# A change to a kernel

A Trainium2 kernel in Tile. Each change is traced through the code before it is run; then its result is given, and at the end why.

## The inputs

From the reference program:

~~~python
D_MODEL = 2048
BATCH = 1
SEQ = 256
DEPTH = 2
N_A_LAYERS = DEPTH // 2
N_B_LAYERS = DEPTH - N_A_LAYERS
RWKV_HEAD_DIM = 64
RWKV_HEADS = D_MODEL // RWKV_HEAD_DIM
DECAY_LORA = max(32, int(round(1.8 * D_MODEL ** 0.5 / 32)) * 32)
AAA_LORA = max(32, int(round(1.8 * D_MODEL ** 0.5 / 32)) * 32)
GATE_LORA = max(32, int(round(0.6 * D_MODEL ** 0.8 / 32)) * 32)
N_MIX = 6
GN_EPS = 64e-5
L2_EPS = 1e-12
HEAD_DIM = 64
N_Q_HEADS = D_MODEL // HEAD_DIM
N_KV_HEADS = max(1, N_Q_HEADS // 8)
Q_PER_KV = N_Q_HEADS // N_KV_HEADS
WINDOW = 128
BLOCK = 128
ROPE_THETA = 10000.0
D_FF = 4 * D_MODEL
RMS_EPS = 1e-6
kernel_name = "yoco_rwkv7_swa_sink_hybrid"
_drawn_inputs = setup_inputs
def setup_inputs(seed: int = 0) -> dict:
    key = jax.random.key(seed)
    ks = list(jax.random.split(key, 40))
    f32 = jnp.float32
    nxt = lambda: ks.pop()
    nrm = lambda shape, scale: jax.random.normal(nxt(), shape, f32) * scale
    D, nA, nB = D_MODEL, N_A_LAYERS, N_B_LAYERS
    H, N = RWKV_HEADS, RWKV_HEAD_DIM
    return {
        "x": nrm((BATCH, SEQ, D), 1.0),
        "a_norm": 1.0 + nrm((nA, D), 0.02),
        "a_mix": jax.random.uniform(nxt(), (nA, N_MIX, D), f32),
        "a_w_rkv": nrm((nA, 3, D, D), D ** -0.5),
        "a_w0": jax.random.uniform(nxt(), (nA, D), f32, -6.0, 0.0),
        "a_w1": nrm((nA, D, DECAY_LORA), D ** -0.5),
        "a_w2": nrm((nA, DECAY_LORA, D), 0.1 * DECAY_LORA ** -0.5),
        "a_a0": nrm((nA, D), 0.5),
        "a_a1": nrm((nA, D, AAA_LORA), D ** -0.5),
        "a_a2": nrm((nA, AAA_LORA, D), 0.1 * AAA_LORA ** -0.5),
        "a_g1": nrm((nA, D, GATE_LORA), D ** -0.5),
        "a_g2": nrm((nA, GATE_LORA, D), GATE_LORA ** -0.5),
        "a_k_k": 0.85 + nrm((nA, D), 0.05),
        "a_k_a": 1.0 + nrm((nA, D), 0.05),
        "a_r_k": nrm((nA, H, N), 0.1),
        "a_ln_x_w": 1.0 + nrm((nA, D), 0.02),
        "a_ln_x_b": nrm((nA, D), 0.02),
        "a_w_out": nrm((nA, D, D), D ** -0.5),
        "mlp_norm": 1.0 + nrm((DEPTH, D), 0.02),
        "mlp_w_up": nrm((DEPTH, D, D_FF), D ** -0.5),
        "mlp_w_down": nrm((DEPTH, D_FF, D), D_FF ** -0.5),
        "kv_norm": 1.0 + nrm((D,), 0.02),
        "w_kv": nrm((D, 2 * N_KV_HEADS * HEAD_DIM), D ** -0.5),
        "k_norm": 1.0 + nrm((HEAD_DIM,), 0.02),
        "b_norm": 1.0 + nrm((nB, D), 0.02),
        "b_w_q": nrm((nB, D, N_Q_HEADS * HEAD_DIM), D ** -0.5),
        "b_q_norm": 1.0 + nrm((nB, HEAD_DIM), 0.02),
        "b_sinks": nrm((nB, N_Q_HEADS), 0.5),
        "b_w_o": nrm((nB, N_Q_HEADS * HEAD_DIM, D), (N_Q_HEADS * HEAD_DIM) ** -0.5),
    }
def setup_inputs(seed=0):
    import zlib
    import numpy as np
    out = dict(_drawn_inputs(seed))
    spreads = {}
    factors = {'a_norm': 2.826,
     'a_w1': 8.0,
     'a_w2': 8.0,
     'a_k_k': 2.78,
     'a_ln_x_w': 5.281,
     'a_ln_x_b': 5.145,
     'kv_norm': 8.0,
     'k_norm': 8.0,
     'b_norm': 8.0,
     'b_q_norm': 8.0,
     'b_sinks': 64.0}
    for name, (base, spread) in spreads.items():
        noise = np.random.default_rng([zlib.crc32(name.encode()), seed]).standard_normal(out[name].shape)
        drawn = base * np.exp(spread * noise) if base else spread * noise
        out[name] = __import__('jax').numpy.asarray(drawn.astype(out[name].dtype))
    for name, factor in factors.items():
        out[name] = (out[name] * factor).astype(out[name].dtype)
    return out
~~~

## The kernel

This version passes the check below. Parts that the changes do not touch are left out, as marked.

~~~python
import math
from collections import deque
from itertools import chain
from contextlib import ExitStack
import numpy as np
import concourse.bass as bass
import concourse.tile as tile
from concourse import mybir
F32 = mybir.dt.float32
F32R = mybir.dt.float32r
AF = mybir.ActivationFunctionType
ALU = mybir.AluOpType
AX = mybir.AxisListType
P = 128
T = 256
D = 2048
KT = D // P
NPAIR = 16
NCH = 4
FF = 8192
RMS_EPS = 1e-6
GN_EPS = 64e-5
EM = math.exp(-0.5)
NXA, NXB = 32, 16
F1 = (5.0, 0.7, 3.0, 2.5, 3.0)
FM = 1.4
FS = 1.3
SIDE = 0.6
LW = 17.0
LP = 4.5
M0 = 17
SUB = 12
PH, PR = 6, (5, 8)
PG = 4
PB = dict(acc=2, ps=2, mg=2, y=1, gn=1)
WB = dict(rv=3, bt=2, st=2, sv=2, ta=2, sq=2, ei=2, nr=2, mk=1, iv=1)
VECS = ["a_norm", "mix0", "mix1", "mix2", "mix3", "mix4", "mix5", "w0", "a0", "k_k", "k_a", "r_k",
        "ln_w", "ln_b", "mlp_norm0", "kv_norm", "b_norm", "mlp_norm1"]
VI = {n: i for i, n in enumerate(VECS)}
def _consts():
    c = {}
    p = np.arange(P)
    c["ident"] = np.eye(P)
    c["hsel"] = p[:, None] // 64 == np.arange(2)[None, :]
# ... lines 45 to 69 left out
def _pack(c):
    at, parts, off = {}, [], 0
    for k, v in c.items():
        v = np.asarray(v, np.float32)
        at[k] = (off, v.shape[1])
        off += v.shape[1]
        parts.append(v)
    return np.ascontiguousarray(np.concatenate(parts, axis=1)), at
CST, CAT = _consts()
CST2, CAT2 = _consts2()
S1W = 7 * T + 68
BKW = 9 * 64
def s1_views(x):
    def c3(a, w=64):
        return x[:, a:a + NCH * w].rearrange("p (c t) -> p c t", c=NCH)
    o = 2 * T + BKW
    return c3(0), c3(T), x[:, 2 * T:o], x[:, o:o + T], c3(o + T, 65), c3(o + 2 * T + 4)
def bk_b(bk):
    return bk[:, 64:].rearrange("p (c a t) -> p c a t", c=NCH, a=2)[:, :, 0, :]
def bk_k(bk, h):
    sl = slice(64 * h, 64 * h + 64)
    return bk[sl, 64 * (1 - h):64 * (9 - h)].rearrange("p (c a t) -> p c a t", c=NCH, a=2)[:, :, 1 - h, :]
def bk_both(bk, h, c):
    a = 64 * (2 * c + 1 - h)
    return bk[64 * h:64 * h + 64, a:a + 128]
class K:
    def __init__(self, tc, d, out, stop=None, dbg=None):
        self.tc, self.nc, self.d, self.out, self.stop, self.dbg = tc, tc.nc, d, out, stop, dbg or {}
    def c(self, name):
        o, w = CAT[name]
        return self.cst[:, o:o + w]
    def c2(self, name):
        o, w = CAT2[name]
        return self.cst2[:, o:o + w]
    def vec(self, name, kt):
        i = VI[name] * KT + kt
        return self.par[:, i:i + 1]
    def xlt(self, name, dt=F32R, tag="xa"):
        shape = [P, 2, T] if dt == F32R else [P, 512]
        return self.xl.tile(shape, dt, tag=tag, bufs=NXA if tag == "xa" else NXB, name=name)
    def t2(self, tag, name):
        return self.wk.tile([P, 512], F32, tag=tag, bufs=WB[tag], name=name)
    def ps(self, name, tag="ps"):
        return self.pp.tile([P, 512], F32, tag=tag, bufs=PB[tag], name=name)
    def acc(self, name):
        self.nacc += 1
        return self.ps(name, self.acc_tags[self.nacc % len(self.acc_tags)])
    def split(self, raw, q, name):
        return self.high_low(raw[q // 2][:, (q % 2) * 512:(q % 2 + 1) * 512], name)
    def high_low(self, src, name):
        nc = self.nc
        k, n = src.shape
        wh = self.wsp.tile([P, 512], F32R, tag="wh", name=f"wh_{name}")[:k, :n]
        wl = self.wsp.tile([P, 512], F32R, tag="wl", name=f"wl_{name}")[:k, :n]
        nc.scalar.activation(wh, src, AF.Copy)
        nc.vector.tensor_tensor(wl, src, wh.bitcast(F32), ALU.subtract)
        return wh, wl
    def load(self, src, name):
        raws = []
        for a in range(0, src.shape[1], 1024):
            b = min(a + 1024, src.shape[1])
            raw = self.wraw.tile([P, 1024], F32, tag="raw", name=f"raw_{name}_{a}")
            self.nc.sync.dma_start(raw[:, :b - a], src[:, a:b])
            raws.append(raw)
        return raws
    def gemm_c(self, src, xt, name):
        nc = self.nc
        raw = self.load(src.rearrange("p k c -> p (k c)"), name)
        ps = self.acc(f"ps_{name}")
# ... lines 139 to 150 left out
    def gemm_t(self, srcs, xt, name, evac):
# ... lines 152 to 154 left out
        def part(t, kb, wh, wl):
            tt = slice(t * P, (t + 1) * P)
            nc.tensor.matmul(pss[t], xt[kb][:, 0, tt], wh, start=(kb == 0), stop=False)
            nc.tensor.matmul(pss[t], xt[kb][:, 1, tt], wh, start=False, stop=False)
            nc.tensor.matmul(pss[t], xt[kb][:, 0, tt], wl, start=False, stop=(kb == nk - 1))
        todo = []
        for g, src in enumerate(srcs):
            raw = self.load(src.rearrange("p k c -> p (k c)"), f"{name}_{g}")
            for q in range(4):
                kb = 4 * g + q
                todo.append((kb, *self.split(raw, q, f"{name}_{g}_{q}")))
                if kb != nk - 2:
                    with self.tc.manual_schedule(engines={mybir.EngineType.PE}):
# ... lines 168 to 173 left out
    def rsqrt(self, v, n, name):
        y = self.sm.tile([P, n], F32, tag=f"ry{n}", bufs=2, name=f"y_{name}")
        self.nc.gpsimd.tensor_tensor(y, v, self.mhalf[:, :n], ALU.pow)
        return y
    def rstd(self, h, name, vector=False):
        nc = self.nc
        ss = self.sm.tile([P, 2, 4], F32, tag="ss", name=f"ss_{name}")
        for n in range(4):
            for t in range(2):
                on_v = vector and (n + t) % 2 == 0
                if vector:
                    junk = self.t2("sv" if on_v else "ei", f"junk_{name}{t}{n}")
                else:
                    junk = self.sm.tile([P, 512], mybir.dt.bfloat16, tag="junk", name=f"junk_{name}{t}{n}")
# ... lines 188 to 192 left out
        v = self.sm.tile([P, 2], F32, tag="ssv", name=f"v_{name}")
# ... lines 194 to 196 left out
    def rstd_row(self, rs, name):
        nc = self.nc
        ps = self.ps(f"rb_{name}")
        for t in range(2):
            dg = self.sm.tile([P, P], F32, tag="dg", name=f"dg_{name}{t}")
            nc.vector.tensor_scalar(dg, self.c("ident"), rs[:, t:t + 1], None, ALU.mult)
            nc.tensor.matmul(ps[:, t * P:(t + 1) * P], self.ones, dg, start=True, stop=True)
        rb = self.sm.tile([P, T], F32, tag="rb", name=f"rbs_{name}")
        nc.scalar.activation(rb, ps[:, :T], AF.Copy)
        return rb
    def xT(self, h, gains, name, tags, banks=("ps",)):
        res = [[] for _ in gains]
        for g in range(KT // 2):
            self.xT_part(g, h, gains, name, tags, banks, res)
        return res
    def xT_part(self, g, h, gains, name, tags, banks, res):
        nc = self.nc
        ps = self.ps(f"xT_{name}{g}", banks[g % len(banks)])
# ... lines 215 to 219 left out
        for jj in range(2):
            kt = 2 * g + jj
            src = ps[:, jj * T:(jj + 1) * T]
            for i, gn in enumerate(gains):
                x = self.xlt(f"x_{name}{i}_{kt}", F32R, tags[i][kt // 8])
                nc.scalar.activation(x[:, 0, :], src, AF.Copy, scale=self.vec(gn, kt))
                nc.vector.scalar_tensor_tensor(x[:, 1, :], src, self.vec(gn, kt), x[:, 0, :].bitcast(F32),
                                               ALU.mult, ALU.subtract)
                res[i].append(x)
    def run(self):
        tc, nc, d = self.tc, self.nc, self.d
        with ExitStack() as es:
            self.cp = es.enter_context(tc.tile_pool(name="cp", bufs=1))
            self.xl = es.enter_context(tc.tile_pool(name="xl", bufs=1))
            self.wraw = es.enter_context(tc.tile_pool(name="wraw", bufs=4))
            self.wsp = es.enter_context(tc.tile_pool(name="wsp", bufs=3))
            self.cst = self.cp.tile([P, CST.shape[1]], F32, name="cst")
            self.par = self.cp.tile([P, len(VECS) * KT], F32, name="par")
            self.ones = self.cp.tile([P, P], F32, name="ones")
            self.load_h0 = self.load_h("x", (nc.sync, nc.sync))
            nc.sync.dma_start(self.cst, d["cst"])
            nc.sync.dma_start(self.par, d["par"])
            nc.vector.memset(self.ones, 1.0)
            self.mhalf = self.cp.tile([P, 8], F32, name="mhalf")
            h = None
            nc.vector.memset(self.mhalf, -0.5)
            self.pp = es.enter_context(tc.tile_pool(name="pp", bufs=1, space=bass.MemoryType.PSUM))
            self.nacc = 0
            for stop, accs, part in (("rwkv", ("acc",), self.rwkv_in_order),
# ... lines 249 to 252 left out
                with tc.tile_pool(name=f"sm{stop}", bufs=1) as self.sm:
# ... lines 254 to 257 left out
    def store(self, h):
        for t in range(2):
            for n in range(4):
                self.nc.sync.dma_start(self.out[t * P:(t + 1) * P, n * 512:(n + 1) * 512], h[t][n])
    def load_h(self, name, eng):
        h = [[None] * 4 for _ in range(2)]
        for n in range(4):
            for t in range(2):
                h[t][n] = self.xlt(f"{name}{t}{n}", F32)
                eng[t].dma_start(h[t][n], self.d["x"][t * P:(t + 1) * P, n * 512:(n + 1) * 512])
        return h
    def rwkv_in_order(self, h):
        with self.tc.manual_schedule(engines={mybir.EngineType.PE}):
            return self.rwkv()
    def fill(self, us):
        self.due = max(self.due, -2.0) + us
        while self.due > 0 and self.queue:
            c = next(self.queue[0], None)
            if c is None:
                self.queue.popleft()
            else:
                self.due -= c
                self.sdue += c
            while self.sdue > SIDE and self.side:
                self.side.popleft()()
                self.sdue -= SIDE
        if not self.queue:
            self.due = 0.0
    def drain(self, gen):
        for _ in gen:
            pass
    def product(self, src, xt, name, done, bank="acc"):
        nc = self.nc
        src = src.rearrange("p k c -> p (k c)")
        ps = self.ps(f"ps_{name}", bank)
        for q in range(4):
            if q % 2 == 0:
                raw = self.load(src[:, 512 * q:512 * q + 1024], f"{name}_{q}")
            wh, wl = self.split(raw, q % 2, f"{name}_{q}")
            for j in range(4):
                kt = 4 * q + j
                nc.tensor.matmul(ps, wh[:, j * P:(j + 1) * P], xt[kt].rearrange("p a t -> p (a t)"),
                                 start=(kt == 0), stop=False, skip_group_check=True)
                nc.tensor.matmul(ps[:, :T], wl[:, j * P:(j + 1) * P], xt[kt][:, 0, :],
                                 start=False, stop=(kt == KT - 1), skip_group_check=True)
                if kt == KT - 1:
                    done(ps)
                yield 0.32
    def rwkv(self):
        tc, nc, d = self.tc, self.nc, self.d
        with ExitStack() as es:
            wk = es.enter_context(tc.tile_pool(name="wk", bufs=1))
            dr = es.enter_context(tc.tile_pool(name="dr", bufs=1, space=bass.MemoryType.DRAM))
            self.wk = wk
            self.queue, self.due, self.ob = deque(), 0.0, {}
            self.side, self.sdue = deque(), 0.0
            self.sp = [dr.tile([2, P, S1W - T], F32, name=f"sp{c}") for c in range(NPAIR // 2)]
            self.za = [dr.tile([64, 32, 64], F32, name=f"za{i}") for i in range(2)]
            self.zx = [dr.tile([4, 32, 32, 64], F32, name=f"zx{i}") for i in range(2)]
            hv = self.cp.tile([P, 4 * KT], F32, name="hv")
            def pv(name):
                i = VI[name] * KT
                return self.par[:, i:i + KT]
# ... lines 321 to 325 left out
            self.bones = self.cp.tile([P, P], F32R, name="bones")
# ... lines 327 to 329 left out
            gm = self.cp.tile([P, 2 * KT], F32, name="gm")
            nc.vector.tensor_tensor(gm[:, KT:], pv("a_norm"), pv("mix1"), ALU.mult)
            nc.vector.tensor_tensor(gm[:, :KT], pv("a_norm"), gm[:, KT:], ALU.subtract)
            dgx, dgs = self.t2("sq", "dgx"), []
            for t in range(2):
                dgs.append(dgx[:, t * P:(t + 1) * P])
                nc.vector.tensor_scalar(dgs[t], self.c("ident"), rs[:, t:t + 1], None, ALU.mult)
            xn = [None] * KT
            xps = [None] * (KT // 2)
            def transposes(g):
                xps[g] = ps = self.ps(f"xT{g}", ("ps", "ps", "y", "gn")[g % 4])
                for jj in range(2):
                    kt = 2 * g + jj
                    for t in range(2):
                        nc.tensor.matmul(ps[:, jj * T + t * P:jj * T + (t + 1) * P],
                                         x[t][kt // 4][:, (kt % 4) * P:(kt % 4 + 1) * P], dgs[t], start=True, stop=True)
            for g in range(4):
                transposes(g)
            def lerp(i, kt, dst):
                nc.vector.scalar_tensor_tensor(dst, xn[kt][:, T:], self.vec(f"mix{i}", kt), xn[kt][:, :T],
                                               ALU.mult, ALU.add)
            def lerp_pool(i, kt, dst):
                nc.scalar.activation(dst, xn[kt][:, T:], AF.Copy, scale=self.vec(f"mix{i}", kt))
                nc.gpsimd.tensor_tensor(dst, dst, xn[kt][:, :T], ALU.add)
            def lerp_hl(i, nm, kt, f):
                lf = wk.tile([P, T], F32, tag="lf", bufs=3, name=f"lf{nm}{kt}")
                f(i, kt, lf)
                o = self.xlt(f"l{nm}{kt}")
                nc.scalar.activation(o[:, 0, :], lf, AF.Copy)
                nc.vector.tensor_tensor(o[:, 1, :], lf, o[:, 0, :].bitcast(F32), ALU.subtract)
                return o
            def key_done(s):
                ks = self.t2("rv", f"k_{s}").rearrange("p (j t) -> p j t", j=2)
                return ks, [lambda ps, j=j: self.join(ks[:, j], ps, f"k{2 * s + j}") for j in range(2)]
            xk = [None] * KT
            kss = {}
            first = []
            for s in range(2):
                kss[s], done = key_done(s)
                for j in range(2):
                    first.append(self.product(d["wrkv"][1, 2 * s + j], xk, f"k{2 * s + j}", done[j], ("acc", "mg")[s]))
            def lora1(i, wname, m, nm, bank, lf_, tags, lfs=None, raw=None):
                per = KT if raw else 1024 // m // 4 * 4
# ... lines 373 to 376 left out
                for kt in range(KT):
                    if kt % per == 0 and per < KT:
                        raw = self.load(d[wname][:, kt:kt + per, :].rearrange("p k c -> p (k c)"), f"{nm}{kt}")[0]
                    for k in range(kt, min(kt + 4, KT)):
                        if k not in lfs:
                            lfs[k] = self.t2(tags[k % len(tags)], f"lf{nm}{k}")[:, :T]
                            lf_(i, k, lfs[k])
                    lf = lfs[kt]
                    o = (kt % per) * m
                    for (a, b), ps in zip(groups, pss):
                        nc.tensor.matmul(ps[:b - a], raw[:, o + a:o + b], lf, start=(kt == 0 and a == 0),
                                         stop=(kt == KT - 1), skip_group_check=True)
                    if kt == KT - 1:
                        lora_out[nm] = pss
                    yield 0.43 * len(groups)
            lora_out = {}
            self.hwa = [wk.tile([96, 2, T], F32R, name=f"hwa{i}") for i in range(2)]
            low = [wk.tile([P, S1W], F32, tag="S1", bufs=2, name=f"low_{n}")[:, :KT * 96] for n in ("w1", "a1")]
            loras = (lora1(3, "w1", 96, "w1", "ps", lerp_pool, ("st", "bt"), raw=low[0]),
                     lora1(4, "a1", 96, "a1", "ps", lerp, ("sv", "mk"), raw=low[1]))
            def lora_block(n):
                for _ in range(n):
                    for gen in loras:
                        next(gen)
            def first_lerp(i, kt, dst):
                src = xps[kt // 2][:, (kt % 2) * T:(kt % 2 + 1) * T]
                nc.scalar.activation(dst, src, AF.Copy, scale=gm[:, kt:kt + 1])
                nc.vector.scalar_tensor_tensor(dst[:, 1:], src[:, :T - 1], gm[:, KT + kt:KT + kt + 1], dst[:, 1:],
                                               ALU.mult, ALU.add)
            for q in range(4):
                for kt in range(4 * q, 4 * q + 4):
                    xk[kt] = lerp_hl(1, "k", kt, first_lerp)
                    xn[kt] = self.xlt(f"xn{kt}", F32, "xb")
                    src = xps[kt // 2][:, (kt % 2) * T:(kt % 2 + 1) * T]
                    nc.scalar.activation(xn[kt][:, :T], src, AF.Copy, scale=self.vec("a_norm", kt))
                    nc.gpsimd.tensor_tensor(xn[kt][:, T + 1:], xn[kt][:, :T - 1], xn[kt][:, 1:T], ALU.subtract)
                    nc.gpsimd.tensor_scalar(xn[kt][:, T:T + 1], xn[kt][:, 0:1], -1.0, None, ALU.mult)
                if q < 2:
                    transposes(2 * q + 4)
                    transposes(2 * q + 5)
                if q == 3:
                    lora_block(4)
                for gen in first:
                    for j in range(4):
                        next(gen)
                if q == 0:
                    for w, n in zip(low, ("w1", "a1")):
                        nc.sync.dma_start(w, d[n].rearrange("p k c -> p (k c)"))
            for gen in first:
                self.drain(gen)
            lora_block(12)
            for gen in loras:
                self.drain(gen)
            hwa = self.pair2("sv", "hwa")[:96]
            nc.scalar.activation(hwa[:, 0], lora_out["w1"][0][:96], AF.Tanh)
            nc.scalar.activation(hwa[:, 1], lora_out["a1"][0][:96], AF.Copy)
            nc.scalar.activation(self.hwa[0], hwa, AF.Copy)
            nc.vector.tensor_tensor(self.hwa[1], hwa, self.hwa[0].bitcast(F32), ALU.subtract)
            lfg, gt = {}, {}
            def lerp_g(kt):
                if kt % 2 == 0:
                    gt[kt // 2] = self.xlt(f"lg{kt // 2}", F32)
                lfg[kt] = gt[kt // 2][:, kt % 2 * T:kt % 2 * T + T]
                lerp_pool(5, kt, lfg[kt])
            def g_lora():
                yield from lora1(5, "g1", 256, "g1", "acc", None, (), lfg)
                sg = self.pair2("rv", "sg")
                for j, gp in enumerate(lora_out["g1"]):
                    nc.scalar.activation(sg[:, j, :], gp, AF.Tanh, scale=0.5)
                nc.vector.tensor_scalar(sg, sg, 0.5, 0.5, ALU.mult, ALU.add)
                self.sg = [wk.tile([P, 2, T], F32R, name=f"sg{i}") for i in range(2)]
                nc.scalar.activation(self.sg[0], sg, AF.Copy)
                nc.vector.tensor_tensor(self.sg[1], sg, self.sg[0].bitcast(F32), ALU.subtract)
            def take(gen, n):
                for _ in range(n):
                    c = next(gen, None)
                    if c is None:
                        return
                    yield c
            gl = g_lora()
            zero = self.t2("ei", "zero")
            tc.keep_in_program_order(nc.gpsimd.memset(zero, 0.0))
            for z in self.zx:
                for q in range(4):
                    nc.sync.dma_start(z.rearrange("b r q t -> (b r q t)").rearrange("(a p t) -> a p t", a=4, p=P)[q], zero)
            xr, xv = [None] * KT, [None] * KT
            rvs = {}
            def rv_product(p, i):
                if p not in rvs:
                    rvs[p] = self.t2("rv", f"rv{p}")
                dst = rvs[p][:, :T] if i == 0 else rvs[p][:, T:]
                nm = ("r", "v")[i // 2]
                yield from self.product(d["wrkv"][i, p], (xr, xv)[i // 2], f"{nm}{p}",
                                        lambda ps: self.join(dst, ps, f"{nm}{p}"))
            side = self.key_low(0)
            ats = {}
            merge = chain.from_iterable(self.merges(c, ats) for c in range(8))
            def step(i):
                if 4 * s + i >= M0:
                    next(merge)
            for s in range(8):
                if s < 6:
                    kss[s + 2], done = key_done(s + 2)
                    for j in range(2):
                        self.queue.append(self.product(d["wrkv"][1, 2 * s + 4 + j], xk, f"k{2 * s + 4 + j}", done[j]))
                else:
                    self.queue.append(rv_product(s - 6, 0))
                    self.queue.append(take(gl, (8, 9)[s - 6]))
                if s == 2:
                    for kt in range(KT):
                        self.side.append(lambda kt=kt: xr.__setitem__(kt, lerp_hl(0, "r", kt, lerp)))
                if s == 6:
                    for kt in range(KT):
                        self.side.append(lambda kt=kt: lerp_g(kt))
                    for kt in range(4):
                        self.side.popleft()()
                    for kt in range(KT):
                        self.side.append(lambda kt=kt: xv.__setitem__(kt, lerp_hl(2, "v", kt, lerp_pool)))
                ks = kss.pop(s)
                side2 = self.key_norm(2 * s, ks, side)
                self.fill(F1[0])
# ... lines 498 to 508 left out
                    side = self.key_low(2 * s + 2)
                self.fill(F1[3])
                step(2)
                self.fill(F1[4])
                step(3)
                self.fill(100.0)
                if s % 2:
                    with tc.high_priority():
                        sub = self.substitute(s // 2)
                        next(sub)
                        if s == 7:
                            self.drain(sub)
            stream = deque([(0, 2), (1, 2)] + [(p, i) for p in range(2, NPAIR) for i in (0, 2)])
            zs = []
            h = [[None] * 4 for _ in range(2)]
            ready = set()
            def products():
                while stream:
                    p, i = stream.popleft()
                    yield from rv_product(p, i)
                    if i == 2:
                        ready.add(p)
            def need(p):
                while p not in ready:
                    next(gp, None)
            gp = products()
            self.queue.append(gp)
            def merge_steps(n):
                for _ in range(n):
                    next(merge)
                    self.fill(FM)
            while self.side:
# ... lines 541 to 543 left out
            st = {0: self.prep_load(0)}
            for _ in self.prep(0, rvs[0], st[0]):
                self.fill(1.0)
            wo = {}
            w0, w1 = self.out_part("wout", 0, zs, wo, "acc"), self.out_part("wout", 1, zs, wo, "ps")
            def start(w):
                self.queue.append(take(w, 28))
                yield 0.0
            for p in range(NPAIR):
                if p in (1, 2):
                    merge_steps(4)
                if p == 13:
                    self.queue.append(take(w0, 28))
                extra = deque([(2, self.bonus(p, rvs[p], st[p]))])
                if p > 0:
                    pe = self.post_pe(p - 1, post, zs)
                    extra += [(PH - PG, pe), (PH, pe)]
                if p + 1 < NPAIR:
                    st[p + 1] = self.prep_load(p + 1)
                    need(p + 1)
                    pr = self.prep(p + 1, rvs[p + 1], st[p + 1])
                    extra += [(k, pr) for k in PR]
                left = len(stream) * 5.1 + LW
                extra = deque(sorted(extra, key=lambda e: e[0]))
                if p == NPAIR - 1:
                    extra.insert(1, (2, start(w1)))
                hop = [0]
                target = (left / (NPAIR - p) + LP) / 11
                def hopf():
                    hop[0] += 1
                    t = target
                    while extra and extra[0][0] <= hop[0]:
                        g = extra.popleft()[1]
                        t -= next(g, 0.0)
                    if t > 0:
                        self.fill(t)
# ... lines 580 to 583 left out
            self.fill(100.0)
            self.drain(self.post_pe(NPAIR - 1, post, zs))
            for _ in range(2):
                for w in (w0, w1):
                    self.drain(take(w, 2))
            def evac_n(n):
                def evac(t, ps):
                    xr = self.t2("rv", f"xr{t}{n}")
                    nc.scalar.dma_start(xr, d["x"][t * P:(t + 1) * P, n * 512:(n + 1) * 512])
                    h[t][n] = self.xlt(f"h{t}{n}", F32, "xa")
                    nc.vector.tensor_tensor(h[t][n], xr, ps, ALU.add)
                return evac
            for n in range(2):
# ... lines 597 to 600 left out
            for n in range(2, 4):
                w = self.out_part("wout", n, zs, wo, ("acc", "mg")[n % 2])
                for i in range(32):
                    next(w)
                    if i % 8 == 7 and i // 8 < (4, 2)[n - 2]:
                        self.xT_part(next(g0), h, ["mlp_norm0"], "m0", [("xa", "xa")], ("ps", "ps", "y", "gn"), self.xt0)
                for t in range(2):
# ... lines 608 to 611 left out
    def out_part(self, w, n, zs, out, bank):
# ... lines 613 to 615 left out
        for g in range(4):
            raw = self.load(d[w][g, n].rearrange("p k c -> p (k c)"), f"{w}{n}_{g}")
            for q in range(4):
                kb = 4 * g + q
                wh, wl = self.split(raw, q, f"{w}{n}_{g}_{q}")
                while len(zs) <= kb:
                    yield 100.0
                for t in range(2):
                    tt = slice(t * P, (t + 1) * P)
                    nc.tensor.matmul(pss[t], zs[kb][:, 0, tt], wh, start=(kb == 0), stop=False)
                    nc.tensor.matmul(pss[t], zs[kb][:, 1, tt], wh, start=False, stop=False)
                    nc.tensor.matmul(pss[t], zs[kb][:, 0, tt], wl, start=False, stop=(kb == KT - 1))
                    yield 0.64
    def three(self, out, w, x, start, stop):
        for i, (a, b) in enumerate(((0, 0), (0, 1), (1, 0))):
            self.nc.tensor.matmul(out, w[a], x[b], start=(start and i == 0), stop=(stop and i == 2))
    def join(self, dst, ps, name):
        nc = self.nc
        lo = self.wk.tile([P, T], F32, tag="lo", bufs=1, name=f"lo_{name}")
        nc.scalar.activation(lo, ps[:, T:], AF.Copy)
        nc.vector.tensor_tensor(dst, ps[:, :T], lo, ALU.add)
    def pair2(self, tag, name):
        return self.t2(tag, name).rearrange("p (j t) -> p j t", j=2)
    def key_low(self, p):
        nc, d, wk = self.nc, self.d, self.wk
        J = range(2)
        pd = wk.tile([P, 2, NCH, 65], F32, tag="pd", bufs=1, name=f"pd{p}")
        nc.gpsimd.memset(pd[:, :, :, 0:1], 0.0)
        ta = self.pair2("ta", f"ta{p}")
        raw = self.wraw.tile([P, 1024], F32, tag="raw", name=f"raw_wa{p}")[:96, :512]
        nc.sync.dma_start(raw.rearrange("k (q x) -> k q x", q=2), d["wa2"][p:p + 2].rearrange("q k a c -> k q (a c)"))
        w = self.high_low(raw, f"wa{p}")
        for j in J:
            q = p + j
            ps = self.ps(f"wa{q}")
            for a in range(2):
                o = (2 * j + a) * P
                self.three(ps[:, a * T:a * T + T], [x[:, o:o + P] for x in w], [x[:, a] for x in self.hwa], True, True)
            nc.scalar.activation(pd[:, j, :, 1:], self.c4(ps[:, :T]), AF.Tanh, bias=self.hv[:, q:q + 1], scale=0.5)
            nc.scalar.activation(ta[:, j], ps[:, T:], AF.Tanh, bias=self.hv[:, 16 + q:17 + q], scale=0.5)
        nc.vector.tensor_scalar(pd[:, :, :, 1:], pd[:, :, :, 1:], 1.0, None, ALU.add)
        for j in J:
            x = pd[:, j].rearrange("p c t -> p (c t)")
            nc.vector.tensor_tensor_scan(x, self.c("scan"), x, 0.0, ALU.mult, ALU.add)
        return pd, ta
    def c4(self, x):
        return x.rearrange("p (c t) -> p c t", c=NCH)
    def key_norm(self, p, k, side):
        nc = self.nc
        J = range(2)
# ... lines 666 to 675 left out
        v8 = self.sm.tile([P, 8], F32, tag="v8", bufs=2, name=f"v8_{p}")
        nc.vector.tensor_scalar(v8, pn[:, :8], 1e-24, None, ALU.max)
        rn = self.rsqrt(v8, 8, f"kn{p}")
        R = self.t2("nr", f"R{p}").rearrange("p (a h e) -> p a h e", a=4, h=2)
        nc.scalar.activation(R.rearrange("p a h e -> p (a h) e"), rn.unsqueeze(2).broadcast_to([P, 8, 64]), AF.Copy,
                             scale=-1.0)
        S1 = [self.wk.tile([P, S1W], F32, tag="S1", bufs=2, name=f"S1_{p + j}") for j in J]
        V = [s1_views(x) for x in S1]
# ... lines 684 to 696 left out
    def key_mid(self, p, k, side):
        nc = self.nc
        J = range(2)
        R, S1, V, ta, Ei, sq = side
# ... lines 701 to 709 left out
        for j in J:
            _, A, BK, kp, E, _ = V[j]
            nc.gpsimd.tensor_tensor(A, self.c4(kk[:, j]), E[:, :, 0:64], ALU.mult)
            nc.vector.scalar_tensor_tensor(bk_b(BK), self.c4(u[:, j]), -0.5, self.c4(Ei[:, j]), ALU.mult, ALU.mult)
            nc.sync.dma_start(self.sp[p // 2][j, :, :S1W - 2 * T], S1[j][:, T:S1W - T])
        return V
    def key_high(self, p, V, ats):
        nc, wk = self.nc, self.wk
        H = [slice(0, 64), slice(64, 128)]
        for j in range(2):
            q = p + j
            _, A, BK, _, _, _ = V[j]
# ... lines 722 to 725 left out
            AT = wk.tile([P, NCH, 64], F32, tag="t1", bufs=10, name=f"AT{q}")
            nc.vector.tensor_tensor(AT, ps, self.c("strict").unsqueeze(1).broadcast_to([P, NCH, 64]), ALU.mult)
            za = self.za[(q // 4) % 2]
            for h in range(2):
                a = h * 16 + (q % 4) * 4
                with self.tc.high_priority():
                    nc.sync.dma_start(za[:, a:a + 4, :], AT[H[h]])
            ats[q] = AT
    def substitute(self, g):
# ... lines 735 to 737 left out
        blk = [slice(32 * b, 32 * b + 32) for b in range(4)]
        iv = [self.t2("ei", f"iv0{g}"), self.t2("iv", f"iv1{g}")]
        At, pr, Vf, Uf = [x[:, a:a + T] for x in iv for a in (0, T)]
        At, U, V = [x.rearrange("p (s t) -> p s t", s=16) for x in (At, Uf, Vf)]
        for b in range(4):
            nc.sync.dma_start(At[blk[b]], za[sub[b], :, sub[b]].rearrange("s q t -> q s t"))
        nc.gpsimd.memset(Uf, 0.0)
        nc.gpsimd.memset(Uf[:, 0:256:17], 1.0)
        for t in range(1, 16):
            yield
            q = pr[:, :t * t].rearrange("p (j s) -> p j s", j=t)
            nc.vector.tensor_tensor(q, U[:, :t, :t], At[:, :t, t].unsqueeze(1).broadcast_to([P, t, t]), ALU.mult)
            nc.vector.tensor_reduce(U[:, :t, t], q, AX.X, ALU.add)
        yield
        nc.vector.tensor_copy(V, U.rearrange("p s t -> p t s"))
        for b in range(4):
            nc.sync.dma_start(zx[b, :, :, sub[b]].rearrange("r q t -> q r t"),
                              iv[1][blk[b]].rearrange("p (r t) -> p r t", t=16))
    def merges(self, c, ats):
        nc = self.nc
        H = [slice(0, 64), slice(64, 128)]
        lo, hi = [[slice(64 * h + a, 64 * h + a + 32) for h in range(2)] for a in (0, 32)]
        A, B = slice(0, 32), slice(32, 64)
        full = slice(0, 64)
        g, i0 = c // 2, c % 2 * 2
        def two(tag, nm):
            x = self.t2(tag, f"{nm}{c}")
            return x, x.rearrange("p (i c t) -> p i c t", i=2, c=NCH)
        tx, ty = ("st", "bt") if c < 5 else ("sq", "nr")
        X, XT = two(tx, "X"), two(ty, "XT")
        for a, x in enumerate((X, XT)):
            z = self.zx[g % 2][:, 16 * a:16 * a + 16].rearrange("b s (h j) t -> h b s (j t)", h=2)
            for h in range(2):
                with self.tc.high_priority():
                    nc.sync.dma_start(x[0][H[h]], z[h, :, :, 256 * i0:256 * i0 + 512])
        off = two("mk", "mk")[1]
        at = [ats[2 * c + i] for i in range(2)]
        for i in range(2):
            nc.gpsimd.tensor_tensor(off[:, i], ats[2 * c + i],
                                    self.c("off16").unsqueeze(1).broadcast_to([P, NCH, 64]), ALU.mult)
        def mm(nm, po, k, L, m, R, n):
            ps = self.ps(f"{nm}{c}", "mg").rearrange("p (i c t) -> p i c t", i=2, c=NCH)
            for i in range(2):
                for j in range(NCH):
                    for h in range(2):
                        nc.tensor.matmul(ps[po[h], i, j, n], L[i][k[h], j, m], R[k[h], i, j, n], start=True, stop=True)
            return ps
        def each(x):
            return [x[:, i] for i in range(2)]
        X = X[1]
        Q, Qv = two("sv", "Q")
        nc.scalar.activation(Qv, mm("p16_", H, H, each(off), full, X, full), AF.Copy)
        yield 1.3
        ps = mm("x16_", lo, lo, each(XT[1]), A, Qv, A)
        ps2 = mm("xt16_", H, H, each(Qv), full, XT[1], full)
        for h in range(2):
            nc.vector.tensor_tensor(X[lo[h], :, :, A], ps[lo[h], :, :, A], X[lo[h], :, :, A], ALU.add)
        nc.vector.tensor_tensor(XT[1], ps2, XT[1], ALU.add)
        yield 2.0
        ps = mm("p32_", hi, lo, at, B, X, A)
        Qv = two("sv", "Q32")[1]
        for h in range(2):
            nc.scalar.activation(Qv[hi[h], :, :, A], ps[hi[h], :, :, A], AF.Copy)
        yield 0.7
        ps = mm("xt32_", lo, hi, each(Qv), A, XT[1], B)
        nc.scalar.activation(XT[1][lo[0], :, :, B], ps[lo[0], :, :, B], AF.Copy)
        nc.vector.tensor_copy(XT[1][lo[1], :, :, B], ps[lo[1], :, :, B])
        nc.sync.dma_start(self.sp[c][:, :, S1W - 2 * T:].rearrange("i p t -> p i t"),
                          XT[0].rearrange("p (i t) -> p i t", i=2))
        yield 0.7
    def prep_load(self, p):
        S1 = self.wk.tile([P, S1W], F32, tag="S1", bufs=2, name=f"S1b_{p}")
        self.nc.sync.dma_start(S1[:, T:], self.sp[p // 2][p % 2])
        return {"S1": S1}
    def prep(self, p, rv, st):
        nc, wk = self.nc, self.wk
        S1 = st["S1"]
        R, A, BK, kp, E, XT = s1_views(S1)
        RA = S1[:, :2 * T].rearrange("p (a c t) -> p c a t", a=2, c=NCH)
        H = [slice(0, 64), slice(64, 128)]
        r, v = rv[:, :T], rv[:, T:]
        nc.vector.tensor_tensor(R, self.c4(r), E[:, :, 1:], ALU.mult)
        SC = [[None] * NCH for _ in range(2)]
# ... lines 821 to 826 left out
        for a in (0, 2):
            for h in range(2):
                x = wk.tile([P, 2, P], F32, tag="t1", bufs=10, name=f"SC{p}{h}{a}")
# ... lines 830 to 835 left out
        ST = self.t2("st", f"ST{p}").rearrange("p (c h t) -> p c h t", c=NCH, h=2)
        SV = self.t2("sv", f"SV{p}").rearrange("p (c h t) -> p c h t", c=NCH, h=2)
        BT = self.t2("bt", f"BT{p}").rearrange("p (h c t) -> p h c t", c=NCH, h=2)
# ... lines 839 to 850 left out
    def bonus(self, p, rv, st):
# ... lines 852 to 858 left out
        bh = self.wk.tile([P, 2, T], F32R, tag="nr", bufs=WB["nr"], name=f"bh{p}")
# ... lines 860 to 865 left out
    def chain(self, p, st, hop):
        nc, wk = self.nc, self.wk
        H = [slice(0, 64), slice(64, 128)]
        kr = [H[1], H[0]]
        R, E, XT, SC, ST, SV, BT = (st[n] for n in ("R", "E", "XT", "SC", "ST", "SV", "BT"))
        yps = self.ps(f"y{p}", "y")
        for c in range(NCH):
# ... lines 873 to 879 left out
            G = wk.tile([P, 64], F32, tag="G", bufs=2, name=f"G{p}{c}")
# ... lines 881 to 892 left out
            if c < NCH - 1:
# ... lines 894 to 903 left out
                if c < NCH - 2:
                    Se = wk.tile([P, 64], F32, tag="Se", bufs=2, name=f"Se{p}{c}")
# ... lines 906 to 912 left out
    def post(self, p, yps, ob):
        nc, wk = self.nc, self.wk
        y3 = self.c4(yps[:, :T])
        mu = wk.tile([P, NCH], F32, tag="mu", name=f"mu{p}")
# ... lines 917 to 922 left out
        var = wk.tile([P, NCH], F32, tag="var", name=f"var{p}")
# ... lines 924 to 928 left out
    def post_pe(self, p, post, zs):
        nc = self.nc
        raw = self.load(self.d["g2"][p].rearrange("p a c -> p (a c)"), f"g2_{p}")[0][:, :2 * P]
# ... lines 932 to 934 left out
        H = [slice(0, 64), slice(64, 128)]
        o, bv = ob[:, :T], ob[:, T:]
        ps = self.ps(f"yt{p}", "gn")
# ... lines 938 to 952 left out
    def mlp(self, h, layer, xtag, htag):
        tc, nc, d = self.tc, self.nc, self.d
        with ExitStack() as es:
            mp = es.enter_context(tc.tile_pool(name=f"mlp{layer}", bufs=3))
            xt = self.xt0[0] if layer == 0 else self.xT(h, ["mlp_norm1"], "m1", [(xtag, xtag)])[0]
            rb = self.rstd_row(self.rstd(h, f"m{layer}"), f"m{layer}")
            for c in range(4):
                hid = []
                for f in range(16):
                    ff = 16 * c + f
                    ps = self.gemm_c(d["up"][layer, ff], xt, f"u{layer}_{ff}")
                    u = mp.tile([P, T], F32, tag="u", name=f"u{layer}_{ff}")
                    w = mp.tile([P, T], F32, tag="w", name=f"w{layer}_{ff}")
# ... lines 966 to 974 left out
                    def evac(t, ps, n=n):
                        nc.vector.tensor_tensor(h[t][n], h[t][n], ps, ALU.add)
                    self.gemm_t([d["down"][layer, 4 * c + g, n] for g in range(4)], hid, f"d{layer}_{c}{n}", evac)
        return h
    def attention(self, h):
        tc, nc, d = self.tc, self.nc, self.d
        with ExitStack() as es:
            ap = es.enter_context(tc.tile_pool(name="ap", bufs=1))
            a2 = es.enter_context(tc.tile_pool(name="a2", bufs=2))
            self.cst2 = ap.tile([P, CST2.shape[1]], F32, name="cst2")
            nc.scalar.dma_start(self.cst2, d["cst2"])
            self.rowv = ap.tile([P, 160], F32, name="rowv")
# ... lines 987 to 990 left out
            for nm, o in (("k", 0), ("q", 64)):
                g = self.rowv[:, o:o + 64]
                for t in range(2):
                    cs = self.c2("cos")[:, t * 32:(t + 1) * 32]
                    sn = self.c2("sin")[:, t * 32:(t + 1) * 32]
                    tb = ap.tile([P, 2, 64], F32, name=f"tab_{nm}{t}")
# ... lines 997 to 1001 left out
            def norm_rope(src, nh, t, nm, dst, name):
                sq = a2.tile([P, 512], F32, tag="sq", name=f"sq_{name}")[:, :nh * 64]
                s3 = src.rearrange("p (h e) -> p h e", e=64)
                nc.scalar.activation(sq, src, AF.Square)
                v = self.sm.tile([P, nh], F32, tag=f"qv{nh}", bufs=2, name=f"qv_{name}")
# ... lines 1007 to 1018 left out
            vs = [ap.tile([P, T], F32, name=f"v_{t}") for t in range(2)]
            kT = [ap.tile([P, T], F32, name=f"kT_{g}") for g in range(4)]
            def kv_evac(t, ps):
                kv = a2.tile([P, 512], F32, tag="q", name=f"k_{t}")
                k = kv[:, :T]
                nc.scalar.activation(k, ps[:, :T], AF.Copy, scale=rs[:, t:t + 1])
                nc.scalar.activation(vs[t], ps[:, T:], AF.Copy, scale=rs[:, t:t + 1])
                kd = a2.tile([P, 4, 2, 64], F32, tag="qr", name=f"kd_{t}")
                norm_rope(k, 4, t, "k", [kd[:, :, 0, :], kd[:, :, 1, :]], f"k{t}")
                ps = self.ps(f"kT{t}", "y")
                for g in range(4):
                    nc.tensor.transpose(ps[:, g * P:(g + 1) * P], kd[:, g].rearrange("p a e -> p (a e)"), self.c("ident"))
                for g in range(4):
                    nc.scalar.activation(kT[g][:, t * P:(t + 1) * P], ps[:, g * P:(g + 1) * P], AF.Copy)
# ... lines 1033 to 1035 left out
            def project(n):
                qT = a2.tile([P, 4, T], F32, tag="qT", bufs=3, name=f"qT{n}")
                def q_evac(t, ps):
                    q = a2.tile([P, 512], F32, tag="q", name=f"q{n}{t}")
                    with tc.high_priority():
                        nc.scalar.activation(q, ps, AF.Copy, scale=rs[:, t:t + 1])
                    qr = a2.tile([P, 512], F32, tag="qr", name=f"qr{n}{t}")
                    norm_rope(q, 8, t, "q", [qr.rearrange("p (h e) -> p h e", e=64)], f"q{n}{t}")
                    ps = self.ps(f"qT{n}{t}", "y")
                    for j in range(4):
                        nc.tensor.transpose(ps[:, j * P:(j + 1) * P], qr[:, j * P:(j + 1) * P], self.c("ident"))
                    nc.scalar.activation(qT[:, :, t * P:(t + 1) * P], ps.rearrange("p (j t) -> p j t", j=4), AF.Copy)
# ... lines 1048 to 1075 left out
                def evac(t, ps, n=n):
                    nc.vector.tensor_tensor(h[t][n], h[t][n], ps, ALU.add)
# ... lines 1078 to 1084 left out
    def softmax(self, a2, qT, kT, a, bank):
        nc = self.nc
        sl = (slice(0, P), slice(P, 384))
        mx, ng, den, es = (self.sm.tile([P, 2, 2], F32, tag=n, bufs=2, name=f"{n}{a}")
# ... lines 1089 to 1092 left out
        for i in range(2):
# ... lines 1094 to 1097 left out
            s = a2.tile([P, 384], F32, tag="s", bufs=4, name=f"s{a + i}")
# ... lines 1099 to 1112 left out
        for i in range(2):
# ... lines 1114 to 1118 left out
            r = a2.tile([P, 384], F32, tag="pt", bufs=4, name=f"pts{a + i}")
# ... lines 1120 to 1138 left out
    def cols(w):
        n, k, m = w.shape
        return ac(w.reshape(n, KT, P, m // P, P).transpose(0, 3, 2, 1, 4))
    def rows(w):
        k, m = w.shape[-2:]
        w = w.reshape(-1, k // 512, 4, P, m // 512, 512).transpose(0, 1, 4, 3, 2, 5)
        return ac(w)
# ... lines 1146 to 1152 left out
def build(arrays, stop=None):
    import concourse.bacc as bacc
    nc = bacc.Bacc("TRN2", target_bir_lowering=False, num_devices=1)
    d = {n: nc.dram_tensor(f"in_{n}", list(a.shape), F32, kind="ExternalInput").ap() for n, a in arrays.items()}
    out = nc.dram_tensor("out_0", (T, D), F32, kind="ExternalOutput").ap()
    with tile.TileContext(nc, schedule_with_timeline_sim=True) as tc:
        K(tc, d, out, stop).run()
    return nc
def kernel(**inputs):
    from concourse.bass_utils import run_bass_kernel_spmd
    arrays = _layout(inputs)
    nc = build(arrays)
    r = run_bass_kernel_spmd(nc, [{f"in_{n}": a for n, a in arrays.items()}], core_ids=[0])
    return r.results[0]["out_0"].reshape(1, T, D)
~~~

## The check

Each version is built for the chip and then run in the instruction-level simulator with its race detector on. The run must end, and the outputs must be finite and agree with the reference within bounds. A version can fail by a data race, a semaphore race, a deadlock, NaN or inf, wrong values, a read of memory that it has not written, or a refusal by the build. The simulator fills memory that was never written with NaN and refuses most reads of bytes that still belong to an earlier tile. Tile gives a tile its slot at its first write; tiles of one tag take their slots in the order in which the code first writes them, while other ready work may be reordered; a deadlock over slots is found when the kernel is built.

## Change 1, to the kernel above

~~~diff
--- before.py
+++ after.py
@@ -411,14 +411,14 @@
                     nc.scalar.activation(xn[kt][:, :T], src, AF.Copy, scale=self.vec("a_norm", kt))
                     nc.gpsimd.tensor_tensor(xn[kt][:, T + 1:], xn[kt][:, :T - 1], xn[kt][:, 1:T], ALU.subtract)
                     nc.gpsimd.tensor_scalar(xn[kt][:, T:T + 1], xn[kt][:, 0:1], -1.0, None, ALU.mult)
-                if q < 2:
-                    transposes(2 * q + 4)
-                    transposes(2 * q + 5)
                 if q == 3:
                     lora_block(4)
                 for gen in first:
                     for j in range(4):
                         next(gen)
+                if q < 2:
+                    transposes(2 * q + 4)
+                    transposes(2 * q + 5)
                 if q == 0:
                     for w, n in zip(low, ("w1", "a1")):
                         nc.sync.dma_start(w, d[n].rearrange("p k c -> p (k c)"))
@@ -468,6 +468,13 @@
                 nm = ("r", "v")[i // 2]
                 yield from self.product(d["wrkv"][i, p], (xr, xv)[i // 2], f"{nm}{p}",
                                         lambda ps: self.join(dst, ps, f"{nm}{p}"))
+            self.sr = dr.tile([3, P, T], F32, name="sr")
+            def r_early(p):
+                lo = wk.tile([P, T], F32, tag="lf", bufs=3, name=f"re{p}")
+                def done(ps):
+                    self.join(lo, ps, f"r{p}")
+                    nc.sync.dma_start(self.sr[p - 2], lo)
+                yield from self.product(d["wrkv"][0, p], xr, f"r{p}", done)
             side = self.key_low(0)
             ats = {}
             merge = chain.from_iterable(self.merges(c, ats) for c in range(8))
@@ -479,10 +486,12 @@
                     kss[s + 2], done = key_done(s + 2)
                     for j in range(2):
                         self.queue.append(self.product(d["wrkv"][1, 2 * s + 4 + j], xk, f"k{2 * s + 4 + j}", done[j]))
+                    if s >= 3:
+                        self.queue.append(r_early(s - 1))
                 else:
                     self.queue.append(rv_product(s - 6, 0))
                     self.queue.append(take(gl, (8, 9)[s - 6]))
-                if s == 2:
+                if s == 1:
                     for kt in range(KT):
                         self.side.append(lambda kt=kt: xr.__setitem__(kt, lerp_hl(0, "r", kt, lerp)))
                 if s == 6:
@@ -518,13 +527,16 @@
                         next(sub)
                         if s == 7:
                             self.drain(sub)
-            stream = deque([(0, 2), (1, 2)] + [(p, i) for p in range(2, NPAIR) for i in (0, 2)])
+            stream = deque([(0, 2), (1, 2)] + [(p, i) for p in range(2, NPAIR) for i in (0, 2) if i or p > 4])
             zs = []
             h = [[None] * 4 for _ in range(2)]
             ready = set()
             def products():
                 while stream:
                     p, i = stream.popleft()
+                    if i == 2 and p in (2, 3, 4):
+                        rvs[p] = self.t2("rv", f"rv{p}")
+                        nc.sync.dma_start(rvs[p][:, :T], self.sr[p - 2])
                     yield from rv_product(p, i)
                     if i == 2:
                         ready.add(p)
~~~

### Trace

1. The diff in order.
 - Hunk 1 moves `transposes(2 * q + 4)` and `transposes(2 * q + 5)` behind the four product steps of each `first` generator. It touches PSUM tags ps, y, gn, acc and mg.
 - Hunk 2 adds the DRAM tile `self.sr` [3, P, T] and `r_early`. The latter uses tag lf (3 slots), an acc bank and a sync DMA.
 - Hunk 3 queues `r_early(s - 1)` for s = 3, 4, 5 and fills `xr` from s = 1 instead of s = 2 (tag xa, 32 slots).
 - Hunk 4 drops (2,0), (3,0) and (4,0) from `stream`. It gives rv2 to rv4 (tag rv, 3 slots) their first write by a sync DMA from `self.sr`.

2. Hunk 1: does a transpose overwrite a bank still to be read? Tags cycle ps, ps, y, gn. Trip q=0 reads xps[0] and xps[1] before transposes 4 and 5 take the two ps banks. Trip q=1 reads xps[2] and xps[3] before 6 and 7 take y and gn. Trips q=2 and q=3 read groups 4 to 7, emitted by the end of q=1. The products moved ahead use acc and mg and need only `xk[4q..4q+3]`, written in the same trip. Nothing there waits on the moved transposes, so the hunk is sound.

3. Hunk 3: is `xr` whole before `r_early(2)` at s=3? `sdue` grows by 0.32 per product step even while `side` is empty. Two products of 16 steps give 10.24 in s=0. The first step of s=1 makes 10.56, and 16 pops cost 9.6, so all sixteen lerps are emitted there. By s=3 the total is above 30, which leaves room even if a left-out line moves a fill. Slots of xa: 8 input tiles, 16 `lk`, 16 `lr` make 40, but the 8 input tiles were last needed by the transposes, so 32 suffice. The read of `xr` is covered.

4. Hunk 2: bytes and legality. `join` reads PSUM on ScalarE and VectorE, with one PSUM input in the VectorE add, and writes `lo` in SBUF. The DMA moves [P, T] F32 to `self.sr[p - 2]`, with indices 0, 1, 2. `fill(100.0)` ends each s with the queue empty, so all three stores are emitted before `products()` reads them, and Tile tracks that dependency. The lf tiles are first written in code order: the `lr` lerps, re2 to re4, then the `lv` lerps. No fault here.

5. Hunk 4: are both halves of rv2 to rv4 written? The DMA fills `[:, :T]`, and `rv_product(p, 2)` finds `p in rvs` and joins into `[:, T:]`. For p≥5 both products remain. Values are right.

6. Hunk 4: can the PE, held in program order by `rwkv_in_order`, block on rv slots? New product order with index: v0=0, v1=1, v2=2, v3=3, v4=4, r5=5, v5=6, r6=7, v6=8, r7=9. Each is 16 steps of 0.32, or 5.12. Tag rv has 3 slots, and the last printed reader of rvs[p] is `self.bonus(p, rvs[p], st[p])`, called from hop 2 of trip p. rv5 therefore needs bonus(2). Until then r5 cannot be joined and keeps one acc bank; v5 keeps the other. `PB` gives acc=2, so the first matmul of r6, emitted after 7·5.12 = 35.84 of filler, cannot start before bonus(2) has read rv2. If r6 precedes bonus(2) in PE order, and bonus(2) or anything it depends on uses the PE later, the two wait on each other.

7. How much filler is emitted before bonus(2)? `merges` yields 4 times for 8 groups, 32 steps. `step` covers 4s+i from 17 to 31 if called for i = 0 to 3, which is 15. Trips p=1 and p=2 take 4 each. That leaves 9 to come before the loop, 12.6 at FM=1.4 (the line is left out). `prep(0)` adds at least about 1, so trip 0 starts near 14.
 Trip 0: three products are popped, leaving 24 in `stream`. The target is ((24·5.1+17)/16+4.5)/11 ≈ 1.20 per hop, about 11 hops by the divisor. The extras at hops 2, 5 and 8 subtract their cost; the 4.5 is sized for them. Net is about 9, at least 8 free hops · 1.2 = 9.6 if only those three hops lose all their filler. So about 23.5.
 Trip 1: `merge_steps(4)` adds 5.6, then hops near 1.16. Extras stand at hops 2, 4 or 6, 5 and 8, so at least 6 hops stay free: 7 or more. So about 36 to 37.
 Trip 2: `merge_steps(4)` adds 5.6 and hop 1 about 1.1. bonus(2) thus comes after about 43 to 45, against 35.84.

8. Correction to step 7 on the extras of trip 1: they are bonus at 2, `pe` at PH−PG=2 and PH=6, `pr` at 5 and 8. The occupied hops are 2, 5, 6, 8, so 7 hops stay free and the estimate only rises. Even if the left-out merge line gave half its filler, bonus(2) would come near 38, still past 35.84.

9. Does the old order hold under the same count? Old indices: v0=0, v1=1, r2=2, v2=3, r3=4, v3=5, r4=6, v4=7, r5=8, v5=9, r6=10. For bonus(2) the limit is 10·5.12 = 51.2, with about 47 emitted. It holds. The three removed r products pull r6 forward by 15.36, while the target shrinks only by about a tenth, since `left` is spread over all sixteen pairs.

10. Does bonus(2) need the PE? Its body is left out, but the F32R tile `bh`, the same dtype as `bones`, points to a matmul operand. Independently, bonus(2) reads `rvs[2]` and `st[2]`, whose prep comes in trip 1 at hops 5 and 8. `need(p)` bounds progress only from below, and `fill` has no look at rv slots.

11. Could reordering free it? Other engines may let ready work pass the waiting rv DMA, but PE work is fixed by the manual schedule. r6 waits for an acc bank, that bank for the join of r5, that join for a slot of rv5, and that slot for bonus(2), behind r6 on the PE. Trip 1 is also near its edge: v4 and r5 wait for bonus(1), v5 starts at 30.72, and about 30 to 31 is emitted by then. For bonus(3) the limit is r7 at 46.08 against more than 50.

12. Weighing: values, first writes and banks of hunks 1 to 3 close. The finding is the filler running ahead of the rv slots: three r products left the stream, so r6 lands on the PE before bonus(2), with both acc banks held. Uncertain are the hidden fill costs and the body of `bonus`, but the overshoot is about 8 of 36. The forecast is a slot deadlock, found at build.

Verdict before the run: it deadlocks (chance of passing: 13 in 100).

### Result

The version deadlocked.

~~~text
DeadlockException: Deadlock detected!
Tile rv4_3910 (needed by I-3911, InstDMACopy from kernel.py::539) is waiting for a slot of tag 'rv' of pool 'wk' (bufs=3); all of that tag's slots are held by rv1_3016, rv2_3638, rv3_3776.
Tile S1b_3_4638 (needed by I-4639, InstDMACopy from kernel.py::822) is waiting for a slot of tag 'S1' of pool 'wk' (bufs=2); all of that tag's slots are held by S1b_1_3761, S1b_2_4204.
Tile ob2_4670 (needed by I-4671, InstTensorScalarPtr from kernel.py::869) is waiting for a slot of tag 'ei' of pool 'wk' (bufs=2); all of that tag's slots are held by ob0_3794, ob1_4229.
Tile ps_v5_4195 (needed by I-4202, InstMatmult from kernel.py::299) is waiting for a slot of tag 'acc' of pool 'pp' (bufs=2); all of that tag's slots are held by ps_r5_4062, ps_v4_3912.
Tile lo_r5_4192 (needed by I-4193, InstActivation from kernel.py::647) is waiting for a slot of tag 'lo' of pool 'wk' (bufs=1); all of that tag's slots are held by lo_v4_4016.
Tile wh_v5_2_4262 (needed by I-4264, InstActivation from kernel.py::124) is waiting for a slot of tag 'wh' of pool 'wsp' (bufs=3); all of that tag's slots are held by wh_g2_0_4240, wh_v5_0_4198, wh_v5_1_4218.
Tile raw_v6_2_0_4596 (needed by I-4597, InstDMACopy from kernel.py::132) is waiting for a slot of tag 'raw' of pool 'wraw' (bufs=4); all of that tag's slots are held by raw_r6_0_0_4364, raw_r6_2_0_4436, raw_v5_2_0_4260, raw_v6_0_0_4513.
If the tiles on a line above must be live at the same time, raise bufs= for their tag or give some of them another tag.
  line 1176, in kernel: nc = build(arrays)
  line 1170, in build: with tile.TileContext(nc, schedule_with_timeline_sim=True) as tc:
~~~

## Trying a fix

Steps 6 and 11 name this loop, one pair early at the edge in step 11: rv4 waits on rv1, rv2, rv3; ps_v5's matmul waits on ps_r5 and ps_v4; lo_r5 waits on lo_v4. The v4 join needs rv4, whose slot needs rv1's later readers.

~~~diff
--- before.py
+++ after.py
@@ -462,7 +462,9 @@
             xr, xv = [None] * KT, [None] * KT
             rvs = {}
+            def rv_tile(p):
+                return self.xlt(f"rv{p}", F32, "xb") if p % 5 > 2 else self.t2("rv", f"rv{p}")
             def rv_product(p, i):
                 if p not in rvs:
-                    rvs[p] = self.t2("rv", f"rv{p}")
+                    rvs[p] = rv_tile(p)
                 dst = rvs[p][:, :T] if i == 0 else rvs[p][:, T:]
                 nm = ("r", "v")[i // 2]
@@ -536,5 +538,5 @@
                     p, i = stream.popleft()
                     if i == 2 and p in (2, 3, 4):
-                        rvs[p] = self.t2("rv", f"rv{p}")
+                        rvs[p] = rv_tile(p)
                         nc.sync.dma_start(rvs[p][:, :T], self.sr[p - 2])
                     yield from rv_product(p, i)
~~~

Pairs 3, 4, 8, 9, 13 and 14 move to xb, whose xn tiles are finished, so rv5 follows rv0 and the window is five pairs. The pair freed by bonus(1) then stops the PE only at index 9, 46.08 of filler, against about 36; bonus(5) has 87 against about 75. No space is added. The risk is xb: if the sixteen zs live there, likely, trip 13 holds 13 plus two, within 16. Left-out uses of xb remain uncertain. Chance of passing: 77 in 100.

The patched version passed the check.

The run confirms that the slot cycle is gone and all values hold; the patched version was not run on a chip. The patch cures the fault for the check and keeps all three early r products. It gives up only spare `xb` slots, and `fill` still does not look at rv slots. The fix names its loop loosely: the main lines of steps 6 and 11 describe the later loop of r6 and bonus(2), and only the edge remark of step 11 places the one in the message. The forecast's "against about 36" is the trace's count for the end of trip 1; by that count bonus(1), at its hop 2, comes near 31. That `zs` lives in `xb` was inferred from left-out lines.

## Why change 1 failed

The rule, from the message and the code: on an engine held in program order, a product that needs a bank held by waiting predecessors may not come before the work that frees the slot they wait for, when that work itself needs the engine later in its order. `fill` emits by time, with no look at rv slots. Before the change (2,0), (3,0) and (4,0) in `stream` gave that room: with rv1 still held, r4 and v4 would have kept both acc banks, and the first product to block would have been r5 at index 8 (40.96), where it is now v5 at index 6 (30.72). The left-out bodies of `bonus` and `prep` hide the exact closing edge.

On a chip. The build stops while the instructions are being ordered, so no program exists and nothing reaches a chip.

The trace in hindsight. Steps 6 and 9 decided it: the shortened stream runs ahead of the three rv slots. The mechanism is right, but the place named is later than the real one.

Step 6 is false in "v5 keeps the other": the message shows v4 and r5 holding the acc banks, and v5's first matmul blocked. It missed `lo` with bufs=1. Step 11 is false in "that join for a slot of rv5, and that slot for bonus(2)": the join of r5 waits for `lo`, and it is rv4 that waits for an rv slot, with rv1 still held.

So the margin of step 12, "about 8 of 36", belongs to a block at 35.84 that was not the first; v5 starts at 6·5.12 = 30.72. Step 11 called that place near its edge. Steps 7, 8 and 10 rested on left-out lines and estimates. Step 7 counts too little: its 23.5 plus 5.6 puts about 29 before the hops of trip 1, but the message numbers `ps_v5_4195` and its matmul I-4202 below `S1b_2_4204`, the tile of trip 1's `prep_load(2)`, so v5 had begun, past 30.72, before those hops and so before bonus(1).

To carry over. When products are removed from a time-paced filler stream on an engine held in program order, recount when each later product asks for its slot and follow what a blocked one holds, single-slot tags such as `lo` included, before the work that frees the slot is emitted.
